# A change to a kernel

A Trainium2 kernel in raw Bass. Each change is traced through the code before it is run; then its result is given, and at the end why.

## The inputs

From the reference program:

~~~python
D_MODEL = 1024
BATCH = 1
SEQ = 256
DEPTH = 2
N_MIXERS = 4
PLE_DIM = 256
ALPHA = (2 * DEPTH) ** 0.25
BETA_INIT = (8 * DEPTH) ** -0.25
LN_EPS = 1e-5
GM_CHUNK = 128
GM_WIDTH = 2 * D_MODEL
GM_GROUPS = 8
FOX_HEADS = 16
FOX_HEAD_DIM = D_MODEL // FOX_HEADS
FOX_BLOCK = 128
GDN_HEADS = 8
GDN_DK = 128
GDN_DV = 128
GDN_CONV = 4
GDN_CHUNK = 64
SSD_INNER = 2 * D_MODEL
SSD_HEAD_DIM = 64
SSD_HEADS = SSD_INNER // SSD_HEAD_DIM
SSD_GROUPS = 4
SSD_STATE = 128
SSD_CONV = 4
SSD_CHUNK = 64
D_FF = 3584
N_EXPERTS = 8
TOP_K = 2
N_LAYERS_PER_MIXER = tuple((DEPTH - m + N_MIXERS - 1) // N_MIXERS for m in range(N_MIXERS))
N_DENSE = (DEPTH + 1) // 2
N_MOE = DEPTH // 2
kernel_name = "hybrid_interleaved_gmlp_fox_gdn_ssd_moe"
~~~

The reference program's inputs, by name, type and shape:

~~~text
x: float32 [1, 256, 1024]
p: float32 [2, 1, 256, 256]
ln_g: float32 [2, 2, 1024]
ln_b: float32 [2, 2, 1024]
gm_w_in: float32 [1, 1024, 4096]
gm_b_in: float32 [1, 4096]
gm_ln_g: float32 [1, 2048]
gm_ln_b: float32 [1, 2048]
gm_w_s: float32 [1, 8, 128, 128]
gm_b_s: float32 [1, 8, 128]
gm_w_out: float32 [1, 2048, 1024]
fox_w_in: float32 [1, 1024, 3088]
fox_b_f: float32 [1, 16]
fox_w_out: float32 [1, 1024, 1024]
gdn_w_in: float32 [0, 1024, 4112]
gdn_conv_w: float32 [0, 4, 3072]
gdn_a_log: float32 [0, 8]
gdn_dt_bias: float32 [0, 8]
gdn_norm_g: float32 [0, 128]
gdn_w_out: float32 [0, 1024, 1024]
ssd_w_in: float32 [0, 1024, 5152]
ssd_conv_w: float32 [0, 4, 3072]
ssd_conv_b: float32 [0, 3072]
ssd_dt_bias: float32 [0, 32]
ssd_a_log: float32 [0, 32]
ssd_d: float32 [0, 32]
ssd_norm_g: float32 [0, 2048]
ssd_w_out: float32 [0, 2048, 1024]
ffn_w_gate: float32 [1, 1024, 3584]
ffn_w_up: float32 [1, 1024, 3584]
ffn_w_down: float32 [1, 3584, 1024]
moe_w_router: float32 [1, 1024, 8]
moe_w_gate: float32 [1, 8, 1024, 3584]
moe_w_up: float32 [1, 8, 1024, 3584]
moe_w_down: float32 [1, 8, 3584, 1024]
ple_w_gate: float32 [2, 1024, 1024]
ple_b_gate: float32 [2, 1024]
ple_w_proj: float32 [2, 256, 1024]
~~~

## The kernel

This version passes the check below. Parts that the changes do not touch are left out, as marked.

~~~python
from contextlib import ExitStack
import concourse.bass as bass
from concourse import mybir
F32 = mybir.dt.float32
F32R = mybir.dt.float32r
BF16 = mybir.dt.bfloat16
I32 = mybir.dt.int32
ALU = mybir.AluOpType
ACT = mybir.ActivationFunctionType
AX = mybir.AxisListType.X
P = 128
W = 512
RAW = 6
SPL = 3
RING = 16
PANEL = 1792
CAP = 96
G3 = 32
FEW = 2
CUT = 64
LN_EPS = 1e-5
def build_trunk(nc, x, p, ln_g, ln_b, gm_w_in, gm_b_in, gm_ln_g, gm_ln_b, gm_w_s, gm_b_s, gm_w_out,
                fox_w_in, fox_b_f, fox_w_out, ffn_w_gate, ffn_w_up, ffn_w_down,
                moe_w_router, moe_w_gate, moe_w_up, moe_w_down, ple_w_gate, ple_b_gate, ple_w_proj, out):
    _, S, D = x.shape
    DEPTH = p.shape[0]
    PD = p.shape[3]
    T = S // P
    KD = D // P
    GW = gm_w_out.shape[1]
    GG = gm_w_s.shape[1]
    GC = GW // GG
    H = fox_b_f.shape[1]
    DH = D // H
    FA = DH + 2
    F = ffn_w_down.shape[1]
    NE = moe_w_router.shape[2]
# ... lines 38 to 42 left out
    N_GIN = 2 * GW // W
# ... lines 44 to 53 left out
    NPAN = F // PANEL
    QTR = PANEL // 4
    CH = PANEL // P
    SLOT = PANEL
    X_BLK = 24
    N_RING = NE * NPAN * X_BLK
    CYC = N_RING // RING
    ROUNDS = -(-S // CAP)
    NQ = CAP * 4
    assert N_RING % RING == 0 and F % PANEL == 0 and QTR == CH * G3 and RING * SLOT == (RAW + 2 * SPL + 2) * 4 * W
    assert ROUNDS * CAP >= S and CAP == 3 * G3
    BIG = NE - FEW
    assert CUT == 2 * G3
    def cut_to(e):
        return CUT if e >= BIG else CAP
# ... lines 69 to 95 stand in the diff
        return (6, 7) if narrow(b) else (6, 7, 0)
# ... lines 97 to 99 left out
    GATE_BANKS = (2, 3, 5, 4)
# ... lines 101 to 103 left out
    ROWS = BIG * CAP + FEW * CUT
# ... lines 105 to 109 left out
    cursor = [base]
    def at(name, shape, dt, offset=None):
        size = 4
        for n in shape[1:]:
            size *= n
        if offset is None:
            offset = cursor[0]
            cursor[0] += (size + 31) // 32 * 32
        return nc.alloc_sbuf_tensor_at(name, shape, dt, offset=offset), offset + (size + 31) // 32 * 32
# ... lines 119 to 122 left out
    ring, _ = at("ring", [P, RING, SLOT], F32, ring_at)
    raw_at = cursor[0]
    raw = keep("raw", [P, RAW, 4, W])
# ... lines 126 to 131 stand in the diff
    par_b = keep("par_b", [P, 4, D])
    xl, _ = at("xl", [P, T, D], F32R, par_b_at)
    par_a = cursor[0]
    b_in, end_a = at("b_in", [P, 2 * GW], F32)
    ln0, _ = at("ln0", [P, 4, D], F32, par_a)
    oth, nxt = at("oth", [P, KD // 2, S], F32R, par_a)
    otl, nxt = at("otl", [P, KD // 2, S], F32R, nxt)
    pn1, nxt = at("pn1", [P, T, PD], F32, nxt)
    pth1, nxt = at("pth1", [P, PD // P, S], F32R, nxt)
# ... lines 141 to 147 stand in the diff
    nxt = max(nxt, e_nxt)
# ... lines 149 to 155 stand in the diff
    iota_at = cursor[0]
    iota_i = keep("iota_i", [P, P], I32)
    iota = keep("iota", [P, P])
# ... lines 159 to 161 left out
    upper_b, nxt = at("upper_b", [P, P], BF16, mask_at)
    ones_b, _ = at("ones_b", [P, P], BF16, mask_at + 2 * P)
# ... lines 164 to 204 left out
    slots_e, w_nxt = at("slots_e", [P, T, NE], F32, w_nxt)
# ... lines 206 to 215 left out
    slots = keep("slots", [P, T, ROUNDS * NE])
# ... lines 217 to 226 left out
    u, nxt = at("u", [P, T, GW], F32, ph)
    v, nxt = at("v", [P, T, GW], F32, nxt)
    ws_raw, _ = at("ws_raw", [P, GG, P], F32, ph)
    ws_t, end = at("ws_t", [P, GG, P], F32, nxt)
    acc, nxt = at("acc", [P, T, D], F32, ph)
    xh, _ = at("xh", [P, T, D], F32R, ph)
    bth, nxt = at("bth", [P, 4, S], F32R, nxt)
    btl, nxt = at("btl", [P, 4, S], F32R, nxt)
    ptl1, _ = at("ptl1", [P, PD // P, S], F32R, nxt + 4 * W)
    sg, nxt = at("sg", [P, T, W], F32, nxt)
    hb, nxt = at("hb", [P, T, W], F32, nxt)
    per_layer = nxt
    spare, _ = at("spare", [P, 2, 4, W], F32R, ph + 4 * T * D)
    assert ph + 4 * T * D + 4 * 8 * W == per_layer
    end = max(end, nxt)
    xt, nxt = at("xt", [P, 2, KD, NQ], F32, ph + 4 * T * D)
    rows_in, _ = at("rows_in", [P, 3, D], F32, ph + 4 * T * D)
# ... lines 244 to 248 left out
    pn0, nxt = at("pn0", [P, T, PD], F32, per_layer)
    pth, nxt = at("pth", [P, PD // P, S], F32R, nxt)
    ptl, nxt = at("ptl", [P, PD // P, S], F32R, nxt)
    turned_hb, _ = at("turned_hb", [P, 4, S], F32, nxt)
    bth2, half_pp = at("bth2", [P, 4, S], F32R, nxt)
    btl2, _ = at("btl2", [P, 4, S], F32R, half_pp)
    pp0, nxt = at("pp0", [P, T, D], F32, nxt)
    end = max(end, nxt)
    sig = acc
    q_nat, nxt = at("q_nat", [P, T, H, FA], F32, ph)
    k_nat, nxt = at("k_nat", [P, T, H, FA], F32, nxt)
    v_nat, nxt = at("v_nat", [P, T, D], F32, nxt)
    qk_t, nxt = at("qk_t", [P, 2, 2 * S], F32, nxt)
    prob, nxt = at("prob", [P, 3, 3 * P], F32, nxt)
    prob_t, nxt = at("prob_t", [P, 2, 3 * P], F32, nxt)
# ... lines 264 to 268 left out
    ps = [nc.alloc_psum_tensor(f"ps{i}", [P, W], F32) for i in range(8)]
# ... lines 270 to 272 left out
    raw_landed2 = [sem(f"raw_landed2_{i}") for i in range(4)]
    streams = [dict(hi=sem(f"hi_split{i}"), lo=sem(f"lo_split{i}"), used=sem(f"used{i}"),
                    tp=sem(f"tp_filled{i}"), tp_hi=sem(f"tp_hi{i}"), tp_lo=sem(f"tp_lo{i}"),
                    var=sem(f"ln_var{i}"), std=sem(f"ln_std{i}"), h=sem(f"h_ready{i}"),
                    gb=sem(f"gate_biased{i}"), gs=sem(f"gate_sigmoid{i}"))
               for i in range(2)]
# ... lines 279 to 346 left out
    xh_ready = sem("xh_ready")
    xl_ready = sem("xl_ready")
# ... lines 349 to 351 left out
    every_ready = sem("every_ready")
    gx_full = sem("gx_full")
    gx_act = sem("gx_act")
    gx_dve = sem("gx_dve")
# ... lines 356 to 369 left out
    last_gate = sem("last_gate")
    proj_copied = sem("proj_copied")
# ... lines 372 to 385 left out
    NB = NE * NPAN
# ... lines 387 to 404 left out
    block = whole.enter_context(nc.Block())
# ... lines 406 to 416 left out
        for i, nb in enumerate(GIN_ORDER):
# ... lines 418 to 433 left out
        def block_loads(first, g0, gate, up, j, skip=0):
# ... lines 435 to 441 left out
        def swiglu_loads(first, g0, gate, up, down, headed=False):
# ... lines 443 to 454 left out
        for nb in range(2):
            for half in range(2):
                load(cols(ple_w_gate[0], nb * W, half))
        for nb in range(N_FIN):
# ... lines 459 to 526 left out
    def _(pool):
        step = [0]
# ... lines 529 to 576 left out
        def norms(dst, layer, s):
            for n in range(2):
                bcast(dst[:, 2 * n, :], ln_g[layer, n], s)
                bcast(dst[:, 2 * n + 1, :], ln_b[layer, n], s)
        pool.wait_ge(gm_biased, 2 * N_GIN)
# ... lines 582 to 591 stand in the diff
        pool.dma_start(pn1[:, :, :], p[1, 0].rearrange("(m p) n -> p m n", p=P)).then_inc(pn_landed[1], 16)
# ... lines 593 to 597 left out
        def gather_rows(first, rows):
            for i in range(2 * T):
                if i == 3:
                    pool.wait_ge(rows_added, first + 1)
# ... lines 602 to 609 left out
        with pool.If(pool.value_load(cnt_i[0:1, 0:1], min_val=0, max_val=S + CAP - CUT) > CAP):
            pool.wait_ge(rows_ready, 2)
# ... lines 612 to 619 stand in the diff
        def round_hi(g, times=1):
            slot, ss = g % RAW, g % SPL
            act.wait_ge(raw_landed[slot], 16 * (g // RAW + 1))
            if g >= SPL:
                act.wait_ge(s0["used"], g - SPL + 1)
            nc.scalar.copy(split[:, ss, 0], raw[:, slot]).then_inc(s0["hi"], times)
        def gate_hi(n):
            act.wait_ge(raw_landed2[n], 16)
# ... lines 628 to 634 left out
        def tp_hi(dst, n=W, which=0):
            st = streams[which]
# ... lines 637 to 640 left out
        def stream_t(dst, q, m):
            return dst[:, 4 * q:4 * q + 4, m * P:(m + 1) * P]
        def ln_sqrt(k, which=0, m=slice(None)):
            act.wait_ge(streams[which]["var"], k)
            nc.scalar.activation(std[:, m], var[:, m], ACT.Sqrt).then_inc(streams[which]["std"], 1)
        def stream_hi(which=0):
# ... lines 647 to 649 left out
        def norm_sqrt(k, m, which=0):
            ln_sqrt((0 if which else 1 + (k - 1) * T) + m + 1, which, slice(m, m + 1))
        def tile_hi(m, which=0):
            for q in range(2):
                tp_hi(stream_t(hth, q, m), W, which)
# ... lines 655 to 742 left out
        def ple(g0, ready, last):
            st = streams[0]
            for nb in range(2):
# ... lines 746 to 749 left out
                for m in range(T):
                    act.wait_ge(st["gb"], nb * T + m + 1)
                    part = sig[:, m, nb * W:(nb + 1) * W]
# ... lines 753 to 758 stand in the diff
                for nb in range(2):
                    pieces = 2 if nb == 1 and m == T - 1 else 1
                    for i in range(pieces):
                        act.wait_ge(st["gb"], 2 * m + nb + i + 1)
                        part = sig[:, m, nb * W + i * (W // pieces):nb * W + (i + 1) * (W // pieces)]
                        nc.scalar.activation(part, part, ACT.Sigmoid).then_inc(st["gs"], 1)
# ... lines 765 to 773 left out
        def small_out(times, bank, n, tok=slice(0, S)):
# ... lines 775 to 780 left out
        def fin_out(i):
            act.wait_ge(s0["used"], G_FIN + 2 * i + 2)
            what, half = FIN_COLS[i] // 2, FIN_COLS[i] % 2
            for m in range(T):
                bank = ps[((i + 1) % 2 * 2 if i < 3 else 0) + m]
                if what < 2:
                    dst = (q_nat, k_nat)[what][:, m, half * (H // 2):(half + 1) * (H // 2), 0:DH]
# ... lines 788 to 850 left out
        nc.scalar.copy(xh[:, 0, :], h[:, 0, :]).then_inc(xh_ready, 1)
        tile_hi(1)
        act.wait_ge(s0["h"], H_NORM3 + 2 * T)
# ... lines 854 to 868 stand in the diff
        def store(e, ready, reuse, copied, row):
            b = FINISHED.index(e) % 2
# ... lines 871 to 873 left out
            if e >= BIG:
                nc.scalar.copy(y_out[:, b, 0:W], ps[5][:, :]).then_inc(y_copied, 2)
# ... lines 876 to 880 left out
            nc.scalar.copy(y_out[:, b, 0:W], ps[2][:, :]).then_inc(y_copied, 1)
            nc.scalar.copy(y_out[:, b, W:W + 2 * P], ps[3][:, 0:2 * P]).then_inc(y_copied, 1)
            act.wait_ge(y_copied, copied)
            act.dma_start(table[bass.ds(row, CAP), 0:3 * 2 * P], y_out[0:CAP, b, :]).then_inc(y_stored[b], 16)
            act.dma_start(table[bass.ds(row, CAP), 3 * 2 * P:D].rearrange("(g p) n -> p g n", g=3),
# ... lines 886 to 892 stand in the diff
                if b or r is not None:
                    act.wait_ge(bt_ready, hid0 + b)
                banks = gate_banks(b)
# ... lines 896 to 905 stand in the diff
                    done = ORDER[b - 1][0]
                    n = FINISHED.index(done)
                    store(done, used0 + (G_MOE + down_at(b - 1) + 8),
                          None if r is None and n < 2 else store0 + 32 * (n // 2),
                          copy0 + 2 * (n + 1), row0 + (1 + first_row(done)))
# ... lines 911 to 917 stand in the diff
        most = act.value_load(cnt_i[0:1, 0:1], min_val=0, max_val=S + CAP - CUT)
        experts(None, range(NB - 1))
        with act.If(most > CAP):
            experts(None, [NB - 1])
            act.wait_ge(rows_added, 2 * T)
            with act.Fori(1, ROUNDS) as r:
                store(NE - 1, act.snap(G_MOE + r * N_RING), act.snap(r * (32 * NE // 2) - 32), act.snap(r * (2 * NE)),
                      act.snap(r * ROWS - (CUT - 1)))
                for b in range(2):
# ... lines 927 to 933 stand in the diff
            for m in range(T):
                nc.scalar.mul(acc[:, m, :], h[:, m, :], ALPHA).then_inc(acc_init, 1)
        with act.If(most <= CAP):
# ... lines 937 to 950 stand in the diff
        s0 = streams[0]
        step = [0, 0]
        def seq(ins, which=0):
            s = (dve_step, dve_step2)[which]
            step[which] += 1
            ins.then_inc(s, 1)
            dve.wait_ge(s, step[which])
        def rest_lo(g, times=1):
            slot, ss = g % RAW, g % SPL
# ... lines 960 to 967 left out
        def tp_lo(dst, hi, n=W, which=0):
            st = streams[which]
# ... lines 970 to 974 left out
        def stream_t(dst, q, m):
            return dst[:, 4 * q:4 * q + 4, m * P:(m + 1) * P]
        def stream_lo(q, m, which=0):
            tp_lo(stream_t(htl, q, m), stream_t(hth, q, m), W, which)
        def ln_var(n_stats, which=0):
# ... lines 980 to 983 left out
        def ln_rstd(k, which=0, m=slice(None)):
# ... lines 985 to 990 left out
        def centre(t, m, part, gain, which=0):
# ... lines 992 to 996 left out
        def acc_stats(m, half, which=0):
# ... lines 998 to 1006 stand in the diff
# ... lines 1007 to 1014 left out
                nc.vector.tensor_scalar(var[:, m:m + 1], mv[:, m, 1:2], LN_EPS, None, ALU.add)\
                    .then_inc(streams[which]["var"], 1)
                if m == T - 1 and meanwhile is not None:
                    meanwhile(1)
                for half in range(2):
                    part = slice(half * W, (half + 1) * W)
                    seq(centre(acc, m, part, par[:, 2 * n, part]), which)
# ... lines 1022 to 1029 stand in the diff
                    dve.wait_ge(s0["used"], g_end)
# ... lines 1031 to 1198 left out
        def ple(g0, pp, last):
            st = streams[0]
            for nb in range(2):
# ... lines 1202 to 1206 left out
                dve.wait_ge(st["used"], g0 + 2 + 2 * nb)
                for m in range(T):
                    nc.vector.tensor_tensor(sig[:, m, part], ps[2 * (1 - nb) + m][:, :], ple_b[:, 0, part], ALU.add)\
                        .then_inc(st["gb"], 1)
                for m in range(T):
                    dve.wait_ge(st["gs"], nb * T + m + 1)
                    seq(nc.vector.tensor_tensor(sig[:, m, part], sig[:, m, part], pp[:, m, part], ALU.mult))
                    nc.vector.tensor_tensor(h[:, m, part], h[:, m, part], sig[:, m, part], ALU.add)\
# ... lines 1215 to 1224 stand in the diff
                    for i in range(pieces):
                        part = slice(nb * W + i * n, nb * W + (i + 1) * n)
                        nc.vector.tensor_tensor(sig[:, m, part], ps[GATE_BANKS[2 * m + nb]][:, i * n:(i + 1) * n],
                                                ple_b[:, 1, part], ALU.add).then_inc(st["gb"], 1)
                    for i in range(pieces):
                        part = slice(nb * W + i * n, nb * W + (i + 1) * n)
                        dve.wait_ge(st["gs"], 2 * m + nb + i + 1)
                        seq(nc.vector.tensor_tensor(sig[:, m, part], sig[:, m, part], pp1[:, m, part], ALU.mult), 1)
                        nc.vector.tensor_tensor(h[:, m, part], h[:, m, part], sig[:, m, part], ALU.add)\
                            .then_inc(st["h"], 1)
        def gate_rest(i):
            rest_lo(G_PLE + 1 + i)
# ... lines 1237 to 1318 left out
        def select(e):
# ... lines 1320 to 1337 stand in the diff
                .then_inc(xl_ready, 1)
# ... lines 1339 to 1351 left out
        def wide(t):
            return t.rearrange("p (m a) -> p m a", a=1).broadcast_to([P, T, NE])
        seq(nc.vector.tensor_tensor(member[:, :, :], eqk[:, :, :], wide(two8[:, :, 1]), ALU.is_ge))
        nc.vector.tensor_tensor(gap[:, :], top8[:, :, 1], top8[:, :, 0], ALU.subtract).then_inc(gap_ready, 1)
# ... lines 1356 to 1362 stand in the diff
        def square(t, of_row):
# ... lines 1364 to 1370 left out
        def by_place(dst, src):
            for m in range(T):
# ... lines 1373 to 1378 stand in the diff
            nc.vector.tensor_copy(expert_i[:, :], expert_f[:, :]).then_inc(placed, 1)
# ... lines 1380 to 1407 left out
        def rows_to_gather():
            for e in range(NE):
# ... lines 1410 to 1425 stand in the diff
                                                  op0=ALU.mult, op1=ALU.add)
# ... lines 1427 to 1433 left out
                                           in1=acc[:, m, :], op0=ALU.mult, op1=ALU.add).then_inc(rows_added, 1)
# ... lines 1435 to 1441 stand in the diff
                for q, bank in enumerate(banks):
                    last = q == len(banks) - 1
                    dve.wait_ge(e_silu, silu0 + (3 * b + (3 if last else q + 1)))
                    ins = nc.vector.tensor_tensor(m_sg[:, q, :], ps[bank][:, 0:QTR], m_sg[:, q, :], ALU.mult)
                    if last:
                        ins.then_inc(e_hid, 1)
# ... lines 1448 to 1451 left out
            def turn_hidden(b):
                dve.wait_ge(e_hid, hid0 + (b + 1))
                if 0 < b < NB - 1:
                    dve.wait_ge(s0["used"], used0 + (G_MOE + down_at(b - 1) + 8))
# ... lines 1456 to 1461 left out
                last.then_inc(bt_ready, 1)
# ... lines 1463 to 1472 stand in the diff
                    select(slice(e, e + 1) if r is None else bass.ds(dve.snap(r * NE + e), 1))
# ... lines 1474 to 1481 stand in the diff
        dve.wait_ge(route_ready, 1)
        most = dve.value_load(cnt_i[0:1, 0:1], min_val=0, max_val=S + CAP - CUT)
        experts(None, range(NB - 1))
        with dve.If(most > CAP):
            experts(None, [NB - 1])
# ... lines 1487 to 1495 stand in the diff
            for r in range(1, ROUNDS):
                for a, z in ((0, BIG), (BIG, NE)):
# ... lines 1498 to 1519 left out
    def _(pe):
        s0 = streams[0]
        def mm(o, a, b, start, stop):
            return nc.tensor.matmul(o, a, b, start=start, stop=stop)
# ... lines 1524 to 1529 left out
        def turn(srcs, which=0):
# ... lines 1531 to 1538 left out
        def turned(which=0):
# ... lines 1540 to 1542 left out
        def cols_granules(g, banks, st=s0, g_of=None, fresh=None, between=None):
# ... lines 1544 to 1556 left out
        def cols_by_tile(g, banks, fresh, between=None):
# ... lines 1558 to 1572 left out
        def rows_granule(g, ah, al, k0, first, final, banks=(0, 1, 2, 3)):
# ... lines 1574 to 1611 left out
        def keep_busy(bank, n, wide=False):
            a, b = (ident, ident) if wide else (ident_b, ones_b)
            for _ in range(n):
                mm(ps[bank][:, 0:P], a[:, :], b[:, :], True, True)
# ... lines 1616 to 1672 left out
        def turn_half(q, which=0):
# ... lines 1674 to 1677 left out
        def turn_tile(m, which=0, between=None):
            for q in range(2):
                n_h[0] += 1
                if q and between is not None:
                    between()
                pe.wait_ge(streams[which]["h"], n_h[0])
                turn(quarter(h, m, q), which)
# ... lines 1685 to 1687 left out
        def down(gv, gs, n0, between=None):
# ... lines 1689 to 1709 left out
        def dense_block(j, gj, between=None):
# ... lines 1711 to 1723 left out
        for m in range(T):
            pe.wait_ge(s0["tp_lo"], nt[0] - T + m + 1)
            tok = slice(m * P, (m + 1) * P)
            for i in range(2):
# ... lines 1728 to 1730 left out
                for kk in range(2):
                    if i:
                        pe.wait_ge(s0["lo"] if kk else down_lo, gd + 1 if kk else 1)
# ... lines 1734 to 1739 left out
        def ple(g0, fresh, between):
# ... lines 1741 to 1764 stand in the diff
        rows_granule(G_PLE, pth, ptl, 0, True, True, banks=(4, 5, 0, 1))
# ... lines 1766 to 1768 left out
        def small(bank, n, wsh, wsl, fresh, tiles=range(T)):
            for m in tiles:
                tok = slice(m * P, (m + 1) * P)
# ... lines 1772 to 1779 left out
        def small_turn(bank, n, times, tiles=range(T)):
# ... lines 1781 to 1930 left out
        pe.wait_ge(proj_copied, 3 * T)
        small(4, NE, wrh, wrl, fresh, (1,))
        small_turn(5, NE, 3, (1,)).then_inc(lg_full, 1)
        keep_busy(7, 26)
        pe.wait_ge(mem_ready, T)
# ... lines 1936 to 1974 stand in the diff
            def gate_up(b):
                e = ORDER[b][0]
                for which, banks in enumerate((gate_banks(b), up_banks(b))):
                    for k in range(KD):
                        slot = landed(gu_at(b) + which * KD + k)
                        for q, bank in enumerate(banks):
                            if which == 1 and k == 0 and bank in gate_banks(b):
                                pe.wait_ge(e_silu, silu0 + (3 * b + gate_banks(b).index(bank) + 1))
                            for t in range(4):
                                if narrow(b):
# ... lines 1985 to 1992 stand in the diff
                pe.wait_ge(bt_ready, hid0 + (b + 1))
                j = ORDER[b][1]
                bt = m_bt_last if b == NB - 1 else m_bt
                got = 0
                first = down_at(b) % RING
                for c in range(CH):
# ... lines 1999 to 2007 left out
                    else:
                        for t, q, n in PIECES:
                            grp, n0 = (t, q) if t < 3 else (q, 3)
# ... lines 2011 to 2016 left out
            def select_turn():
                pe.wait_ge(sel_ready, sel0 + 1)
                for m in range(T):
                    last = nc.tensor.transpose(ps[4][0:CAP, m * P:(m + 1) * P], sel[:, m, :], ident[:, :])
                last.then_inc(st_full, 1)
# ... lines 2022 to 2038 stand in the diff
                    e, j = ORDER[b - 1]
                    if j == 0 and e not in (0, BIG):
                        pe.wait_ge(y_copied, copy0 + 2 * (FINISHED.index(e - 1) + 1))
# ... lines 2042 to 2044 left out
        def last_stage(sel_done):
            for m in range(T):
                for half in range(2):
                    if m == 0:
                        pe.wait_ge((last_low, last_high)[half], 1)
                        pe.wait_ge(st_copied, sel_done)
# ... lines 2051 to 2061 stand in the diff
        with pe.If(most <= CAP):
            last_stage(1)
# ... lines 2064 to 2070 stand in the diff
_INS = ["x", "p", "ln_g", "ln_b", "gm_w_in", "gm_b_in", "gm_ln_g", "gm_ln_b", "gm_w_s", "gm_b_s", "gm_w_out",
        "fox_w_in", "fox_b_f", "fox_w_out", "ffn_w_gate", "ffn_w_up", "ffn_w_down",
        "moe_w_router", "moe_w_gate", "moe_w_up", "moe_w_down", "ple_w_gate", "ple_b_gate", "ple_w_proj"]
def kernel(**inputs):
# ... lines 2075 to 2080 left out
    for name in _INS:
        a = _np.ascontiguousarray(inputs[name])
        arrays[f"in_{name}_dram"] = a
        args.append(nc.dram_tensor(f"in_{name}_dram", a.shape, _mybir.dt.from_np(a.dtype), kind="ExternalInput").ap())
    shape = _np.shape(inputs["x"])
    args.append(nc.dram_tensor("out_dram", shape, _mybir.dt.float32, kind="ExternalOutput").ap())
# ... lines 2087 to 2089 left out
~~~

## The check

Each version is built for the chip and then run in the instruction-level simulator with its race detector on. The run must end, and the outputs must be finite and agree with the reference within bounds. A version can fail by a data race, a semaphore race, a deadlock, NaN or inf, wrong values, a read of memory that it has not written, or a refusal by the build. The simulator fills memory that was never written with NaN and refuses most reads of bytes that still belong to an earlier tile.

## Change 1, to the kernel above

~~~diff
--- before.py
+++ after.py
@@ -69,27 +69,22 @@
     def first_row(e):
         return e * CAP if e < BIG else BIG * CAP + (e - BIG) * CUT
     def block_order():
-        wide = [(e, j) for e in range(1, BIG) for j in range(NPAN)]
-        few = [(e, j) for e in range(BIG, NE) for j in range(NPAN)]
-        between = len(few) - NPAN
-        order = [(0, j) for j in range(NPAN)]
-        for i, block in enumerate(wide):
-            order.append(block)
-            for k in range(between):
-                if (k + 1) * len(wide) // (between + 1) == i + 1:
-                    order.append(few[k])
-        return order + few[between:]
+        order = [(e, j) for e in range(BIG) for j in range(NPAN)]
+        order.insert(1, (BIG, 0))
+        order.insert(6, (BIG, 1))
+        return order + [(NE - 1, j) for j in range(NPAN)]
     ORDER = block_order()
     FINISHED = [e for e, j in ORDER if j == NPAN - 1]
-    assert len(ORDER) == NE * NPAN and FINISHED[-1] == NE - 1
+    assert FEW == 2 and NPAN == 2 and len(ORDER) == NE * NPAN and FINISHED[-1] == NE - 1
     def narrow(b):
         return ORDER[b][0] >= BIG
     def block_before(b):
         same = [a for a in range(b) if narrow(a) == narrow(b)]
         return same[-1] if same else None
-    FIRST_BANKS = (3, 5)
-    REST_BANKS = (2, 3, 5)
-    NGX = 2 + 2 * KD
+    GX_BANK = (0, 1, 4, 6, 7, 0, 1, 4, 3, 5, 2, 3, 5, 2, 3, 5)
+    XT_AT = (0, 2, 3, 4, 5, 6, 1, 7)
+    EXPERTS_AT = (((0, 0, 1), (1, BIG, 1), (2, 1, 2)), ((0, 3, 3), (3, NE - 1, 1)))
+    HALF_1 = 1
     def gate_banks(b):
         return (0, 1) if narrow(b) else (0, 1, 4)
     def up_banks(b):
@@ -126,6 +121,7 @@
     split = keep("split", [P, SPL, 2, 4, W], F32R)
     split1, _ = at("split1", [P, SPL + 1, 2, 4, W], F32R, raw_at + (RAW - 2) * 4 * 4 * W)
     hth_at = cursor[0]
+    ht, _ = at("ht", [P, KD, S], F32, hth_at)
     hth = keep("hth", [P, KD, S], F32R)
     htl = keep("htl", [P, KD, S], F32R)
     par_b_at = cursor[0]
@@ -141,7 +137,7 @@
     assert nxt <= end_a
     pp1, nxt = at("pp1", [P, T, D], F32, par_a)
     zeros, nxt = at("zeros", [P, W // 2], F32, nxt)
-    every, e_nxt = at("every", [P, T, NE, CAP], F32R, nxt)
+    every0, e_nxt = at("every0", [P, T, 4, CAP], F32R, nxt)
     sel, nxt = at("sel", [P, T, CAP], F32, nxt)
     sel_t, nxt = at("sel_t", [P, S], F32, nxt)
     m_bt, nxt = at("m_bt", [P, 3, CH, G3], F32, nxt)
@@ -149,7 +145,11 @@
     assert nxt <= end_a
     y_out, _ = at("y_out", [P, 2, 3 * 2 * P], F32, par_b_at)
     table = nc.dram_tensor("expert_rows", (TABLE + 1, D), F32)
+    ple_b_at = cursor[0]
     ple_b = keep("ple_b", [P, DEPTH, D])
+    every1, e_nxt = at("every1", [P, T, 4, CAP], F32R, ple_b_at)
+    assert e_nxt <= ple_b_at + 4 * D
+    every = (every0, every1)
     ident = keep("ident", [P, P])
     upper = keep("upper", [P, P])
     ones = keep("ones", [P, P])
@@ -582,10 +582,6 @@
         norms(ln0, 0, ln0_landed)
         pool.wait_ge(mixed, 2 * T * 2)
         norms(par_b, 1, ln1_landed)
-        def gate_rest(n):
-            pool.wait_ge(streams[1]["hi"], n + 1)
-            pool.tensor_tensor(split1[:, n, 1], raw[:, n], split1[:, n, 0].bitcast(F32), ALU.subtract)\
-                .then_inc(streams[1]["lo"], 1)
         pool.wait_ge(streams[0]["used"], G_FFN)
         pool.dma_start(pn0[:, :, :], p[0, 0].rearrange("(m p) n -> p m n", p=P)).then_inc(pn_landed[0], 16)
         pool.wait_ge(streams[0]["h"], 4 * T)
@@ -612,8 +608,6 @@
             for b in range(2):
                 pool.wait_ge(y_stored[b], 32 * (4 * ROUNDS - b))
             gather_rows(2 * T, 1 + TABLE - CUT)
-        for n in range(4):
-            gate_rest(n)
     @block.scalar
     def _(act):
         s0 = streams[0]
@@ -753,6 +747,11 @@
                     nc.scalar.activation(part, part, ACT.Sigmoid).then_inc(st["gs"], 1)
                 for m in range(T):
                     tp_hi(stream_t(hth, nb, m))
+        def last_tile(m, dst):
+            for q in range(2):
+                act.wait_ge(streams[1]["tp"], 2 * m + q + 1)
+                nc.scalar.copy(stream_t(dst, q, m), ps[6 + q][:, :].rearrange("p (c t) -> p c t", t=P))\
+                    .then_inc(streams[1]["tp_hi"], 1)
         def last_ple():
             st = streams[1]
             for m in range(T):
@@ -854,15 +853,11 @@
         nc.scalar.copy(xh[:, 1, :], h[:, 1, :]).then_inc(xh_ready, 1)
         small_out(3, 4, NE, slice(P, S))
         projected(G_PROJ, pp1, (4, 5, 0, 1), range(T, 2 * T))
-        def first_gathered(done):
-            act.wait_ge(gx_full, done * NGX + 1)
-            nc.scalar.copy(xt[:, 0, 0:4, 0:CAP], ps[FIRST_BANKS[0]][:, 0:4 * CAP].rearrange("p (k s) -> p k s", k=4))\
-                .then_inc(gx_act, 1)
-        def rest_gathered(full):
-            for n in range(0, 2 * KD, 2):
-                c0 = 0 if n // KD else CAP
-                act.wait_ge(gx_full, full + (2 + n + 1))
-                nc.scalar.copy(xt[:, n // KD, n % KD, c0:NQ], ps[REST_BANKS[n % 3]][:, 0:NQ - c0]).then_inc(gx_act, 1)
+        def gathered(half, full):
+            for k in range(0, KD, 2):
+                n = half * KD + k
+                act.wait_ge(gx_full, full + n + 1)
+                nc.scalar.copy(xt[:, half, k, :], ps[GX_BANK[n]][:, 0:NQ]).then_inc(gx_act, 1)
         def unfold_last():
             act.wait_ge(s0["used"], USED_MOE)
             nc.scalar.copy(y_last[0:CUT, 0:W], ps[5][0:CUT, :]).then_inc(last_low, 1)
@@ -886,7 +881,7 @@
                           y_out[CAP:P, b, :].rearrange("p (g n) -> p g n", g=3)).then_inc(y_stored[b], 16)
         def experts(r, blocks=range(NB)):
             used0, full0, store0, copy0, row0, hid0, gx0 = [0 if r is None else act.snap(r * n)
-                                                            for n in (N_RING, 1, 32 * NE // 2, 2 * NE, ROWS, NB, NGX)]
+                                                            for n in (N_RING, 1, 32 * NE // 2, 2 * NE, ROWS, NB, 2 * KD)]
             for b in blocks:
                 e, j = ORDER[b]
                 act.wait_ge(s0["used"], used0 + (G_MOE + gu_at(b) + KD))
@@ -896,10 +891,10 @@
                 for q, bank in enumerate(banks):
                     nc.scalar.activation(m_sg[:, q, :], ps[bank][:, 0:QTR], ACT.Silu)\
                         .then_inc(e_silu, 4 - len(banks) if q == len(banks) - 1 else 1)
-                if b == 0:
-                    rest_gathered(gx0)
-                if b == 0 and r is None:
-                    act.wait_ge(gx_full, NGX)
+                if b == HALF_1:
+                    gathered(1, gx0)
+                if b == HALF_1 and r is None:
+                    act.wait_ge(gx_full, 2 * KD)
                     for m in range(T):
                         nc.scalar.mul(acc[:, m, :], h[:, m, :], ALPHA).then_inc(acc_init, 1)
                 if b and ORDER[b - 1][1] == NPAN - 1:
@@ -911,7 +906,7 @@
                 if (e, j) == (NE - 1, SEL_J + 1):
                     act.wait_ge(st_full, full0 + 1)
                     nc.scalar.copy(sel_t[0:CUT, :], ps[4][0:CUT, 0:S]).then_inc(st_copied, 1)
-        first_gathered(0)
+        gathered(0, 0)
         act.wait_ge(gap_ready, 1)
         nc.scalar.activation(gap[:, :], gap[:, :], ACT.Exp).then_inc(gap_exp, 1)
         act.wait_ge(route_ready, 1)
@@ -927,7 +922,7 @@
                     act.wait_ge(y_stored[b], act.snap(r * (32 * NE // 2)))
                 for m in range(T):
                     nc.scalar.copy(xh[:, m, :], h[:, m, :]).then_inc(xh_ready, 1)
-                first_gathered(r)
+                gathered(0, act.snap(r * (2 * KD)))
                 experts(r)
             act.wait_ge(s0["used"], USED_ALL)
             act.wait_ge(rows_added, 2 * T)
@@ -937,14 +932,14 @@
             experts(None, [NB - 1])
         nc.scalar.activation(std[:, 0:1], var[:, 0:1], ACT.Sqrt)
         unfold_last()
+        norm_sqrt(1, 0, 1)
         gate_hi(0)
-        norm_sqrt(1, 0, 1)
         gate_hi(1)
+        last_tile(0, ht)
+        norm_sqrt(1, 1, 1)
         gate_hi(2)
-        tile_hi(0, 1)
-        norm_sqrt(1, 1, 1)
+        last_tile(1, hth)
         gate_hi(3)
-        tile_hi(1, 1)
         last_ple()
     @block.vector
     def _(dve):
@@ -998,9 +993,6 @@
             seq(nc.vector.bn_stats(stats[:, m, half, :], acc[:, m, half * W:(half + 1) * W]), which)
         def norm(k, total, par, n, which=0, meanwhile=None):
             for m in range(T):
-                if m > 0 and which == 1:
-                    stream_lo(0, m - 1, which)
-                    stream_lo(1, m - 1, which)
                 total(m, 0)
                 if m > 0 and which == 0:
                     stream_lo(0, m - 1, which)
@@ -1022,8 +1014,9 @@
                     if half == 0:
                         ln_rstd((0 if which else 1 + (k - 1) * T) + m + 1, which, slice(m, m + 1))
                     scale_bias(h, acc, m, part, par[:, 2 * n + 1, part]).then_inc(streams[which]["h"], 1)
-            for q in range(2):
-                stream_lo(q, T - 1, which)
+            if which == 0:
+                for q in range(2):
+                    stream_lo(q, T - 1, which)
         def residual(k, g_end):
             def total(m, half):
                 if m == T - 1 and half == 1:
@@ -1215,10 +1208,22 @@
                         .then_inc(st["h"], 1)
                 for m in range(T):
                     stream_lo(nb, m)
+        def gate_lo(n):
+            dve.wait_ge(streams[1]["hi"], n + 1)
+            nc.vector.tensor_tensor(split1[:, n, 1], raw[:, n], split1[:, n, 0].bitcast(F32), ALU.subtract)\
+                .then_inc(streams[1]["lo"], 1)
         def last_ple():
             st = streams[1]
+            gate_lo(0)
+            for q in range(2):
+                dve.wait_ge(st["tp_hi"], T + q + 1)
+                nc.vector.tensor_tensor(stream_t(htl, q, 1), ps[6 + q][:, :].rearrange("p (c t) -> p c t", t=P),
+                                        stream_t(hth, q, 1).bitcast(F32), ALU.subtract).then_inc(st["tp_lo"], 1)
             for m in range(T):
                 for nb in range(2):
+                    if m == 0:
+                        for n in (1,) if nb == 0 else (2, 3):
+                            gate_lo(n)
                     pieces = 2 if nb == 1 and m == T - 1 else 1
                     n = W // pieces
                     dve.wait_ge(last_gate, 2 * m + nb + 1)
@@ -1320,18 +1325,13 @@
             for m in range(T):
                 ins = nc.vector.tensor_scalar(sel[:, m, :], iota[:, 0:CAP], slots[:, m, e], None, ALU.is_equal)
             ins.then_inc(sel_ready, 1)
-        def select_first(slot):
-            for m in range(T):
-                ins = nc.vector.tensor_scalar(every[:, m, 0, :], iota[:, 0:CAP], slot(m), None, ALU.is_equal)
-            ins.then_inc(every_ready, 1)
-        def select_rest(at_e):
-            for half, first in ((0, 1), (1, 4)):
-                n = 4 * half + 4 - first
+        def select_half(half, at_e):
+            for a, e, n in EXPERTS_AT[half]:
                 for m in range(T):
                     ramp = iota[:, 0:CAP].rearrange("p (a s) -> p a s", a=1).broadcast_to([P, n, CAP])
-                    slot = slots[:, m, at_e(first, n)].rearrange("p (e a) -> p e a", a=1).broadcast_to([P, n, CAP])
-                    ins = nc.vector.tensor_tensor(every[:, m, first:first + n, :], ramp, slot, ALU.is_equal)
-                ins.then_inc(every_ready, 1)
+                    slot = slots[:, m, at_e(e, n)].rearrange("p (e a) -> p e a", a=1).broadcast_to([P, n, CAP])
+                    ins = nc.vector.tensor_tensor(every[half][:, m, a:a + n, :], ramp, slot, ALU.is_equal)
+            ins.then_inc(every_ready, 1)
         def rest_x(first, m):
             dve.wait_ge(xh_ready, first + (m + 1))
             nc.vector.tensor_tensor(xl[:, m, :], h[:, m, :], xh[:, m, :].bitcast(F32), ALU.subtract)\
@@ -1356,7 +1356,6 @@
         dve.wait_ge(rank_full, 1)
         ranks = ps[2][:, 0:T * NE].rearrange("p (m e) -> p m e", e=NE)
         seq(nc.vector.tensor_tensor(slots_e[:, :, :], member[:, :, :], ranks, ALU.mult))
-        select_first(lambda m: slots_e[:, m, 0:1])
         loads = ps[2][:, T * NE:(T + 1) * NE]
         seq(nc.vector.scalar_tensor_tensor(out=load_key[:, :], in0=loads, scalar=16.0, in1=tie[:, :],
                                            op0=ALU.mult, op1=ALU.add))
@@ -1373,6 +1372,8 @@
                 seq(nc.vector.tensor_tensor(picked[:, m, :, :], perm[:, :, :], square(src[:, m, :], False), ALU.mult))
             seq(nc.vector.tensor_reduce(dst, picked[:, :, :, :], AX, ALU.add))
         by_place(slots[:, :, 0:NE], slots_e)
+        for half in range(2):
+            select_half(half, lambda e, n: slice(e, e + n))
         def route_weights():
             seq(nc.vector.tensor_tensor(above[:, :, :], perm[:, :, :], square(number[:, :], False), ALU.mult))
             seq(nc.vector.tensor_reduce(expert_f[:, :], above[:, :, :], AX, ALU.add))
@@ -1410,16 +1411,11 @@
                 seq(nc.vector.tensor_scalar(row_of[:, :, e], slots[:, :, e], float(first_row(e)), None, ALU.add))
             seq(nc.vector.memset(row_of[:, :, NE - 1], 0.0))
             rows_of_tokens(1 + ROWS - CUT)
-        def first_gathered(done):
-            dve.wait_ge(gx_full, done * NGX + 2)
-            nc.vector.tensor_copy(xt[:, 0, 4:8, 0:CAP], ps[FIRST_BANKS[1]][:, 0:4 * CAP].rearrange("p (k s) -> p k s", k=4))\
-                .then_inc(gx_dve, 1)
-        def rest_gathered(full):
-            for n in range(1, 2 * KD, 2):
-                c0 = 0 if n // KD else CAP
-                dve.wait_ge(gx_full, full + (2 + n + 1))
-                nc.vector.tensor_copy(xt[:, n // KD, n % KD, c0:NQ], ps[REST_BANKS[n % 3]][:, 0:NQ - c0])\
-                    .then_inc(gx_dve, 1)
+        def gathered(half, full):
+            for k in range(1, KD, 2):
+                n = half * KD + k
+                dve.wait_ge(gx_full, full + n + 1)
+                nc.vector.tensor_copy(xt[:, half, k, :], ps[GX_BANK[n]][:, 0:NQ]).then_inc(gx_dve, 1)
         def add_weighted(m, half, bank):
             part = acc[:, m, half * W:(half + 1) * W]
             return nc.vector.scalar_tensor_tensor(out=part, in0=ps[bank][:, :], scalar=wcur[:, m:m + 1], in1=part,
@@ -1435,7 +1431,7 @@
         def weights(e):
             nc.vector.tensor_copy(wcur[:, :], comb[:, :, e])
         def experts(r, blocks=range(NB)):
-            used0, silu0, hid0, full0, gx0 = [0 if r is None else dve.snap(r * n) for n in (N_RING, 3 * NB, NB, 1, NGX)]
+            used0, silu0, hid0, full0, gx0 = [0 if r is None else dve.snap(r * n) for n in (N_RING, 3 * NB, NB, 1, 2 * KD)]
             def hidden(b):
                 dve.wait_ge(s0["used"], used0 + (G_MOE + gu_at(b) + 2 * KD))
                 banks = up_banks(b)
@@ -1463,10 +1459,9 @@
             for b in blocks:
                 e, j = ORDER[b]
                 hidden(b)
-                if b == 0:
-                    rest_gathered(gx0)
-                    dve.wait_ge(gx_full, gx0 + NGX)
                 turn_hidden(b)
+                if b == HALF_1:
+                    gathered(1, gx0)
                 if (e, j) == (NE - 1, SEL_J):
                     if r is not None:
                         dve.wait_ge(st_full, full0)
@@ -1474,8 +1469,7 @@
                 if r is None:
                     for i in ADD_AT.get(b, ()):
                         add_rows(i, 0)
-        first_gathered(0)
-        select_rest(lambda e, n: slice(e, e + n))
+        gathered(0, 0)
         route_weights()
         rows_to_gather()
         weights(NE - 1)
@@ -1487,9 +1481,9 @@
             with dve.Fori(1, ROUNDS) as r:
                 for m in range(T):
                     rest_x(dve.snap(r * T), m)
-                select_first(lambda m: slots[:, m, bass.ds(dve.snap(r * NE), 1)])
-                select_rest(lambda e, n: bass.ds(dve.snap(r * NE + e), n))
-                first_gathered(r)
+                for half in range(2):
+                    select_half(half, lambda e, n: bass.ds(dve.snap(r * NE + e), n))
+                gathered(0, dve.snap(r * (2 * KD)))
                 experts(r)
             for e in range(NE):
                 seq(nc.vector.tensor_scalar(row_of[:, :, e], slots[:, :, e], float(first_row(e)), None, ALU.add))
@@ -1741,24 +1735,43 @@
             cols_by_tile(g0, [2, 3], fresh, between)
             pe.wait_ge(proj_copied, 2 * T)
             cols_granules(g0 + 2, [0, 1], between=lambda: turn_half(0))
-        def last_ple(between):
+        def last_turn(m, between=None):
+            for q in range(2):
+                if q and between is not None:
+                    between()
+                pe.wait_ge(streams[1]["h"], 2 * m + q + 1)
+                if m:
+                    pe.wait_ge(streams[1]["tp_hi"], q + 1)
+                for c in range(4):
+                    last = nc.tensor.transpose(ps[6 + q][:, c * P:(c + 1) * P],
+                                               h[:, m, (4 * q + c) * P:(4 * q + c + 1) * P], ident[:, :])
+                last.then_inc(streams[1]["tp"], 1)
+        def last_ple():
             st = streams[1]
-            for m in range(T):
-                tok = slice(m * P, (m + 1) * P)
-                for nb in range(2):
-                    bank = ps[GATE_BANKS[2 * m + nb]]
-                    for k in range(KD):
-                        if nb == 0 and k % 4 == 0:
-                            pe.wait_ge(st["tp_lo"], 2 * m + k // 4 + 1)
-                        if m == 0 and k % 4 == 0:
-                            pe.wait_ge(st["lo"], 2 * nb + k // 4 + 1)
-                        w = split1[:, 2 * nb + k // 4]
-                        mm(bank[:, :], hth[:, k, tok], w[:, 0, k % 4], k == 0, False)
-                        mm(bank[:, :], hth[:, k, tok], w[:, 1, k % 4], False, False)
-                        last = mm(bank[:, :], htl[:, k, tok], w[:, 0, k % 4], False, k == KD - 1)
-                        if m == 0 and nb == 1 and k == 3:
-                            between()
-                    last.then_inc(last_gate, 1)
+            for nb in range(2):
+                bank = ps[GATE_BANKS[nb]]
+                for k in range(KD):
+                    if k % 4 == 0:
+                        if nb == 0:
+                            pe.wait_ge(st["tp_hi"], k // 4 + 1)
+                        pe.wait_ge(raw_landed2[2 * nb + k // 4], 16)
+                    last = mm(bank[:, :], ht[:, k, 0:P], raw[:, 2 * nb + k // 4, k % 4, :], k == 0, k == KD - 1)
+                last.then_inc(last_gate, 1)
+                if nb == 0:
+                    last_turn(1)
+            tok = slice(P, S)
+            for nb in range(2):
+                bank = ps[GATE_BANKS[2 + nb]]
+                for k in range(KD):
+                    if k % 4 == 0:
+                        if nb == 0:
+                            pe.wait_ge(st["tp_lo"], k // 4 + 1)
+                        pe.wait_ge(st["lo"], 2 * nb + k // 4 + 1)
+                    w = split1[:, 2 * nb + k // 4]
+                    mm(bank[:, :], hth[:, k, tok], w[:, 0, k % 4], k == 0, False)
+                    mm(bank[:, :], hth[:, k, tok], w[:, 1, k % 4], False, False)
+                    last = mm(bank[:, :], htl[:, k, tok], w[:, 0, k % 4], False, k == KD - 1)
+                last.then_inc(last_gate, 1)
         fresh = nt[0]
         turn_tile(0)
         pe.wait_ge(part_added, (NJ - 1) * 2 * T + 2)
@@ -1936,39 +1949,26 @@
         prefix(2, NE, member_b, upper_b, ones_b)
         mm(ps[2][:, T * NE:(T + 1) * NE], ones_b[:, :], member_b[:, 0, :], True, False)
         mm(ps[2][:, T * NE:(T + 1) * NE], ones_b[:, :], member_b[:, 1, :], False, True).then_inc(rank_full, 1)
-        def gather_expert_0(x_at, at_e):
-            pe.wait_ge(xh_ready, x_at)
-            pe.wait_ge(xl_ready, x_at)
-            pe.wait_ge(every_ready, at_e)
+        def gather(half, at_e, gx0):
+            pe.wait_ge(every_ready, at_e + half)
             for k in range(KD):
-                o = ps[FIRST_BANKS[k // 4]][:, k % 4 * CAP:(k % 4 + 1) * CAP]
+                n = half * KD + k
+                same = [a for a in range(n) if GX_BANK[a] == GX_BANK[n]]
+                if same:
+                    pe.wait_ge((gx_act, gx_dve)[same[-1] % 2], gx0 + (same[-1] // 2 + 1))
                 for x in (xh, xl):
                     for m in range(T):
-                        last = mm(o, x[:, m, k * P:(k + 1) * P], every[:, m, 0, :], x is xh and m == 0,
+                        one = every[half][:, m, :, :].rearrange("p e s -> p (e s)")
+                        last = mm(ps[GX_BANK[n]][:, 0:NQ], x[:, m, k * P:(k + 1) * P], one, x is xh and m == 0,
                                   x is xl and m == T - 1)
-                if k % 4 == 3:
-                    last.then_inc(gx_full, 1)
-        def gather_rest(at_e, gx0):
-            for n in range(2 * KD):
-                half, k = n // KD, n % KD
-                if k == 0:
-                    pe.wait_ge(every_ready, at_e + (half + 1))
-                if n >= 3:
-                    pe.wait_ge((gx_act, gx_dve)[(n - 3) % 2], gx0 + (2 + (n - 3) // 2))
-                e0 = 4 * half if half else 1
-                o = ps[REST_BANKS[n % 3]][:, 0:(4 * half + 4 - e0) * CAP]
-                for x in (xh, xl):
-                    for m in range(T):
-                        one = every[:, m, e0:4 * half + 4, :].rearrange("p e s -> p (e s)")
-                        last = mm(o, x[:, m, k * P:(k + 1) * P], one, x is xh and m == 0, x is xl and m == T - 1)
                 last.then_inc(gx_full, 1)
         def scatter_last(bank, m, half):
             return mm(ps[bank][:, :], sel_t[0:CUT, m * P:(m + 1) * P], y_last[0:CUT, half * W:(half + 1) * W],
                       True, True)
         def experts(r):
             land0, hid0, copy0, sel0, gx0 = [0 if r is None else pe.snap(r * n)
-                                             for n in (16 * CYC, NB, 2 * NE, 1, 1 + KD)]
-            silu0, at_e = [n if r is None else pe.snap(r * step + n) for step, n in ((3 * NB, 0), (3, 1))]
+                                             for n in (16 * CYC, NB, 2 * NE, 1, KD)]
+            silu0, at_e = [n if r is None else pe.snap(r * step + n) for step, n in ((3 * NB, 0), (2, 1))]
             def landed(n):
                 pe.wait_ge(ring_landed[n % RING], land0 + 16 * (n // RING + 1))
                 return n % RING
@@ -1985,8 +1985,8 @@
                                     grp, quarter = t % 2, t // 2 * 2 + q
                                 else:
                                     grp, quarter = (t, q) if t < 3 else (q, 3)
-                                tok = e % 4 * CAP + grp * G3
-                                last = mm(ps[bank][t * G3:(t + 1) * G3, 0:QTR], xt[:, e // 4, k, tok:tok + G3],
+                                tok = XT_AT[e] % 4 * CAP + grp * G3
+                                last = mm(ps[bank][t * G3:(t + 1) * G3, 0:QTR], xt[:, XT_AT[e] // 4, k, tok:tok + G3],
                                           ring[:, slot, quarter * QTR:(quarter + 1) * QTR], k == 0, k == KD - 1)
                         last.then_inc(s0["used"], 1)
             def down(b):
@@ -2022,17 +2022,17 @@
             for b in range(NB + 1):
                 if b < NB:
                     if b == 0:
-                        pe.wait_ge(gx_act, gx0 + 1)
-                        pe.wait_ge(gx_dve, gx0 + 1)
+                        gather(0, at_e, gx0)
+                        pe.wait_ge(gx_act, gx0 + KD // 2)
+                        pe.wait_ge(gx_dve, gx0 + KD // 2)
                     else:
                         pe.wait_ge(e_hid, hid0 + b)
-                    if b == 1:
-                        pe.wait_ge(gx_act, gx0 + (1 + KD))
-                        pe.wait_ge(gx_dve, gx0 + (1 + KD))
                     gate_up(b)
-                    if b == 0:
+                    if b == HALF_1:
                         pe.wait_ge(route_ready, 1)
-                        gather_rest(at_e, gx0)
+                        gather(1, at_e, gx0)
+                        pe.wait_ge(gx_act, gx0 + KD)
+                        pe.wait_ge(gx_dve, gx0 + KD)
                     if ORDER[b] == (NE - 1, SEL_J + 1):
                         select_turn()
                 if b:
@@ -2051,11 +2051,13 @@
                     scatter_last(LAST_BANKS[2 * m + half], m, half).then_inc(last_full, 1)
             n_h[0] = nt[1] = 0
             keep_busy(7, 60)
-            turn_tile(0, 1, lambda: keep_busy(3, 10))
+            last_turn(0, lambda: keep_busy(3, 10))
             keep_busy(3, 4)
-            last_ple(lambda: turn_tile(1, 1))
+            last_ple()
         keep_busy(7, 20)
-        gather_expert_0(T, 1)
+        pe.wait_ge(proj_copied, 4 * T)
+        pe.wait_ge(xh_ready, T)
+        pe.wait_ge(xl_ready, T)
         experts(None)
         pe.wait_ge(route_ready, 1)
         most = pe.value_load(cnt_i[0:1, 0:1], min_val=0, max_val=S + CAP - CUT)
@@ -2064,7 +2066,8 @@
         with pe.If(most > CAP):
             with pe.Fori(1, ROUNDS) as r:
                 pe.wait_ge(y_copied, pe.snap(r * (2 * NE)))
-                gather_expert_0(pe.snap((r + 1) * T), pe.snap(r * 3 + 1))
+                pe.wait_ge(xh_ready, pe.snap((r + 1) * T))
+                pe.wait_ge(xl_ready, pe.snap((r + 1) * T))
                 experts(r)
             last_stage(ROUNDS)
     whole.close()
~~~

### Trace

1. The diff, in order.
- `block_order`: new expert order, and new tables `GX_BANK`, `XT_AT`, `EXPERTS_AT`, `HALF_1 = 1`.
- `ht`: an F32 alias of `hth`.
- `every` becomes `every0` (in `par_a`) and `every1` (over `ple_b`).
- Pool: loses `gate_rest`, so its `split1` low parts move to DVE `gate_lo`.
- Act: `last_tile` replaces `tile_hi(.,1)`. `gathered(half, full)` replaces `first_gathered`/`rest_gathered`, on `gx_full`, `gx_act`, `xt`.
- DVE: `norm` drops `stream_lo` for which==1, `last_ple` adds low parts of tile 1, `select_half` writes `every`, and `gathered` is on `gx_dve`. In `experts` the gather copy moves from between `hidden(0)` and `turn_hidden(0)` to after `turn_hidden(1)`.
- PE: `last_turn`, a new `last_ple`, `gather(half, at_e, gx0)`, `gate_up` indexed by `XT_AT`, and half 1 gathered after `gate_up(1)`.
- The round loops get matching steps.

2. Order. BIG = 6, NPAN = 2, NB = 16. The list is (0,0),(6,0),(0,1),(1,0),(1,1),(2,0),(6,1),(2,1),(3,0),(3,1),(4,0),(4,1),(5,0),(5,1),(7,0),(7,1). There are 16 entries and `FINISHED` = 0,1,6,2,3,4,5,7, so the asserts hold.

3. Do the gather tables agree? Half 0 places experts 0, 6, 1, 2 at 0..3; half 1 places 3, 4, 5, 7 at 0..3. `XT_AT` gives 0→0, 6→1, 1→2, 2→3, 3→4, 4→5, 5→6, 7→7. They match. Experts of the second half first appear at block 8, long after the copies.

4. `every1` has 2·4·96·4 = 3072 bytes and fits in the first 4096 of `ple_b`. It covers only `ple_b[:,0]`, read by DVE in the layer-0 `ple`; `select_half` writes it later on DVE. Layer 1 reads `ple_b[:, 1, part]`, outside the overlay. `every0` is the same size as `every1` and smaller than the old `every`.

5. Half 0 gather on PE. Banks for n = 0..7 are 0,1,4,6,7,0,1,4. At n = 5 the earlier user is 0, so the wait is `gx_act >= 1`. At n = 6 it is 1, `gx_dve >= 1`. At n = 7 it is 2, `gx_act >= 2`. Act copies n = 0,2,4,6 and DVE 1,3,5,7, so those counts match. Both reach 4 = KD//2, and PE waits for both before `gate_up(0)`. Projection reads of banks 4, 5, 0, 1 are covered by `proj_copied, 4 * T`. `every_ready` becomes 1 then 2, and `at_e` = 1 asks for 1 and 2; in a round r the step is 2, which fits two increments per round.

6. Block 0. PE issues `gate_up(0)`; b = 0 has no `down`. Act makes its SiLUs. DVE runs `hidden(0)`, then `turn_hidden(0)`, whose condition `0 < b` is false, so no wait on `used`. `bt_ready` becomes 1 and `m_bt` holds block 0.

7. Block 1, PE. It waits `e_hid >= 1`, issues `gate_up(1)`, waits `route_ready`, then enters `gather(1, ...)`. Banks for n = 8..15 are 3,5,2,3,5,2,3,5. n = 8, 9, 10 have no earlier user and run. n = 11 (bank 3) waits `gx_act >= 8//2 + 1 = 5`. n = 12 (bank 5) waits `gx_dve >= 9//2 + 1 = 5`.

8. Block 1, Act. It waits for gate granules `gu_at(1) + KD`, writes the SiLUs, and enters `gathered(1, gx0)`. It copies n = 8 and n = 10, giving `gx_act` = 6. PE therefore passes n = 11 and stops at n = 12, awaiting `gx_dve` = 5. DVE has contributed only four from half 0.

9. Block 1, DVE. The order is `hidden(b)`, `turn_hidden(b)`, `if b == HALF_1: gathered(1, gx0)`. `hidden(1)` waits `gu_at(1) + 2 * KD`, met by `gate_up(1)`, and its SiLU counts are met. Then comes `turn_hidden(1)`: since `0 < 1 < NB - 1`, it executes `dve.wait_ge(s0["used"], used0 + (G_MOE + down_at(b - 1) + 8))`, with b-1 = 0. Is that count reached without `down(0)`?

10. `down_at`'s definition is left out, so its place is checked against printed uses. `store` waits on the same expression for the finished output, so it marks the end of `down(b-1)`. `hidden(1)` waits `gu_at(1) + 2*KD` on the same counter, and PE reaches it with 16 + 16 = 32 granules, before any `down`. Hence `gu_at(1)` = 16 and `down_at(0)` = 32, and the wait asks for G_MOE + 40. Only 32 are counted after `gate_up(1)`; the other 8 can come only from `down(0)`.

11. Where is `down(0)` on PE? In iteration b = 1 the `if b:` part handling `ORDER[b - 1]` comes textually after `gather(1, at_e, gx0)` and after `pe.wait_ge(gx_dve, gx0 + KD)`. The call itself is in an omitted line inside that part, which still follows the gather. PE cannot reach it, because its own stream stops at n = 12.

12. Can another engine raise `gx_dve`? The printed increments are only in DVE `gathered`. Its half-1 call stands behind `turn_hidden(1)` in one in-order queue; the Trainium skill's VectorE material calls that queue strict FIFO. The old code ran its copies before `turn_hidden(0)`, at b = 0, where no `used` wait exists. The moved call meets a wait the old position did not.

13. The cycle: PE at n = 12 waits for DVE's copy of n = 9. DVE waits for `down(0)`'s eight `used` increments. PE issues those after the gather. No timing of DMA or Act breaks it, and it lies on the unconditional path `experts(None)`.

14. Remaining places, briefly. `ht` takes tokens 0..127 and `last_tile(1, hth)` tokens 128..255, disjoint columns. `last_turn(1)` waits `tp_hi` q+1 before reusing banks 6 and 7. In the tail DVE computes low parts for tile 1 after `tp_hi` 3 and 4, and PE uses `tp_lo` 1 and 2; counts agree. Four `gate_lo` calls fill `lo` 1..4. All this comes after block 1 and is never reached.

15. Weighing. No fault was found before block 1 in the printed lines: half-0 banks and overlays close by steps 4 and 5. The block-1 cycle is certain on every schedule. The forecast is a hang with PE in `gather(1)` and DVE in `turn_hidden(1)`.

Verdict before the run: it deadlocks (chance of passing: 3 in 100).

### Result

The version deadlocked.

~~~text
DeadlockException: Deadlock detected!
simulate(): machine quiescent with 53 timeline(s) still parked — deadlock:
  core 0 I-11397: parked on SemWait { wait: SyncWait { sync_type: semaphore, id: 219, ant_name: Some("gx_dve"), wait_mode: sem_ge_imm, wait_value: Some(5), wait_reg: None }, receive_overhead_ns: 29 }
  core 0 I-5299: p
~~~

## Trying a fix

Steps 7 to 13 found this fault. The message parks a wait for `gx_dve` at 5, PE's wait at n = 12; its second entry is cut. The repair must put DVE's half-1 copies before the `used` wait in `turn_hidden(1)`, keeping the gather at block 1.

~~~diff
--- before.py
+++ after.py
@@ -1460,7 +1460,7 @@
                 e, j = ORDER[b]
                 hidden(b)
-                turn_hidden(b)
                 if b == HALF_1:
                     gathered(1, gx0)
+                turn_hidden(b)
                 if (e, j) == (NE - 1, SEL_J):
                     if r is not None:
~~~

After `hidden(1)` DVE needs only `gx_full` for its copies, so `gx_dve` reaches 5 and then 8, PE leaves the gather and issues `down(0)`, and `turn_hidden(1)` can pass. No count changes; Act's next SiLU group still waits for `bt_ready`. `every1` lies apart from `m_bt`, so `turn_hidden(0)` harms no half-1 operand. The remaining risk is a fault in the rewritten tail or in left-out tables, hidden by the early hang; a pass is more likely. Chance of passing: 82 in 100.

The patched version passed the check.

The run confirms that the moved call ends the deadlock and that no later fault shows in the simulator; the patched version was not run on a chip. The patch cures the fault and keeps the half-1 gather at block 1. It gives up only the place of `turn_hidden(1)` ahead of DVE's half-1 copies. The round loop calls the same `experts`, so the printed code shows no second place to mend.

## Why change 1 failed

A wait holds everything behind it in its engine's stream. This comes from the code, with the strict FIFO queue that the Trainium skill (TensorE: Matmul & The Clock Gate) gives VectorE. Before the change `rest_gathered(gx0)` ran ahead of `turn_hidden(0)`, where `0 < b` is false, so no `used` wait of `turn_hidden` in the same round stood in front of a gather copy. A chip (not run) would hang too, since the waits can never be met; the Trainium skill names unsatisfiable semaphore waits as a cause of hangs.

The trace in hindsight. The forecast before the first run was right. Step 9 decided it, with step 7 giving the value 5 that the message prints. Step 12 is false in "at b = 0, where no `used` wait exists": `hidden(0)` waits on `s0["used"]` for `gu_at(b) + 2 * KD`, which `gate_up(0)` meets; only `turn_hidden(0)` has none. The step's attribution is also off: the words strict FIFO stand in the TensorE and PSUM pages, while the VectorE pages speak of one in-order queue. Steps 10 and 11 rested on left-out lines, the definition of `down_at` and the call of `down`; the result and the pass after one move bear them out. The patched version settles the doubts about overlays, expert places and the tail of step 14 only as far as the simulator goes.

To carry over. When a PSUM evacuation, or any other step that another engine waits for, moves to another place in an engine's in-order stream, list the waits now in front of it. Check that none needs, directly or through a further engine, work which the waiting engine issues only after its own wait for that step.
